# A change to a kernel

A Trainium2 kernel in Tile. Each change is traced through the code before it is run; then its result is given, and at the end why.

## The inputs

From the reference program:

~~~python
D_MODEL = 1024
BATCH = 1
SEQ = 2048
DEPTH = 1
DEC_BATCH = 8
DEC_SEQ = 4
PAST_LEN = 16384
PAGE_SIZE = 128
D_MIX = D_MODEL
D_RWKV = D_MIX // 2
D_POOL = D_MIX - D_RWKV
HEAD_SIZE = 64
N_HEADS = D_RWKV // HEAD_SIZE
D_DECAY_LORA = 64
D_AAA_LORA = 64
POOL_WINDOWS = (2, 4, 8, 16)
N_POOL_GROUPS = len(POOL_WINDOWS)
POOL_GROUP = D_POOL // N_POOL_GROUPS
POOL_BUF = max(POOL_WINDOWS) - 1
D_SHIFT = 3 * D_RWKV + D_DECAY_LORA + D_AAA_LORA
D_IN = D_SHIFT + D_RWKV + 2 * D_POOL
NORM_EPS = 1e-6
GN_EPS = 64e-5
L2_EPS = 1e-12
kernel_name = "hymba_rwkv7_pool_decode_step"
_drawn_inputs = setup_inputs
def setup_inputs(seed: int = 0) -> dict:
    key = jax.random.key(seed)
    ks = jax.random.split(key, 24)
    n = jax.random.normal
    L = DEPTH
    return {
        "x_prompt": n(ks[0], (BATCH, SEQ, D_MODEL), jnp.float32),
        "x_sample": n(ks[1], (DEC_BATCH, DEC_SEQ, D_MODEL), jnp.float32),
        "state_shift": n(ks[2], (L, DEC_BATCH, D_SHIFT), jnp.float32),
        "state_wkv": 0.3 * n(ks[3], (L, DEC_BATCH, N_HEADS, HEAD_SIZE, HEAD_SIZE), jnp.float32),
        "state_pool": n(ks[4], (L, DEC_BATCH, POOL_BUF, D_POOL), jnp.float32),
        "norm_w": 1.0 + 0.05 * n(ks[5], (L, D_MODEL), jnp.float32),
        "w_in": n(ks[6], (L, D_MODEL, D_IN), jnp.float32) * D_MODEL ** -0.5,
        "mu_shift": jax.random.uniform(ks[7], (L, D_SHIFT), jnp.float32),
        "w_decay_b": 0.1 * n(ks[8], (L, D_DECAY_LORA, D_RWKV), jnp.float32) * D_DECAY_LORA ** -0.5,
        "w0": n(ks[9], (L, D_RWKV), jnp.float32),
        "w_aaa_b": 0.5 * n(ks[10], (L, D_AAA_LORA, D_RWKV), jnp.float32) * D_AAA_LORA ** -0.5,
        "a0": 0.1 * n(ks[11], (L, D_RWKV), jnp.float32),
        "k_k": 0.85 + 0.1 * n(ks[12], (L, D_RWKV), jnp.float32),
        "k_a": 1.0 + 0.1 * n(ks[13], (L, D_RWKV), jnp.float32),
        "r_k": 0.1 * n(ks[14], (L, N_HEADS, HEAD_SIZE), jnp.float32),
        "gn_w": 1.0 + 0.05 * n(ks[15], (L, D_RWKV), jnp.float32),
        "gn_b": 0.02 * n(ks[16], (L, D_RWKV), jnp.float32),
        "pool_w": n(ks[17], (L, N_POOL_GROUPS, POOL_GROUP, POOL_GROUP), jnp.float32) * POOL_GROUP ** -0.5,
        "pool_scale": 0.5 + 0.1 * n(ks[18], (L, D_POOL), jnp.float32),
        "w_out": n(ks[19], (L, D_MIX, D_MODEL), jnp.float32) * D_MIX ** -0.5,
        "norm_f": 1.0 + 0.05 * n(ks[20], (D_MODEL,), jnp.float32),
    }
def setup_inputs(seed=0):
    import zlib
    import numpy as np
    out = dict(_drawn_inputs(seed))
    spreads = {}
    factors = {'w_decay_b': 4.87, 'gn_w': 3.021, 'gn_b': 7.329}
    for name, (base, spread) in spreads.items():
        noise = np.random.default_rng([zlib.crc32(name.encode()), seed]).standard_normal(out[name].shape)
        drawn = base * np.exp(spread * noise) if base else spread * noise
        out[name] = __import__('jax').numpy.asarray(drawn.astype(out[name].dtype))
    for name, factor in factors.items():
        out[name] = (out[name] * factor).astype(out[name].dtype)
    return out
~~~

## The kernel

This version passes the check below. Parts that the changes do not touch are left out, as marked.

~~~python
import math
from contextlib import ExitStack
import concourse.bass as bass
import concourse.tile as tile
from concourse import mybir
from concourse.masks import make_identity
from concourse._compat import with_exitstack
F32 = mybir.dt.float32
F32R = mybir.dt.float32r
I32 = mybir.dt.int32
AF = mybir.ActivationFunctionType
ALU = mybir.AluOpType
P = 128
T = 2048
D = 1024
G = 512
NG = T // G
KC = D // P
NPAIR = 4
CH = 64
NCH = G // CH
NM = 25
DECAY_C = math.exp(-0.5)
NORM_EPS = 1e-6
GN_EPS = 64e-5
L2_EPS = 1e-12
WINS = (2, 4, 8, 16)
SB, ST = 8, 4
NS = SB * ST
XB = 12
MU, NW, W0, A0, KK, KA, RK, GW, GB, PSC, NPAR = 0, 13, 21, 25, 29, 33, 37, 41, 45, 49, 53
def rsqrt_newton(nc, pool, out, v, shape, nm, iters=3):
    u = pool.tile(shape, F32, tag="nwt", name=f"nwt_{nm}", bufs=2)
    nc.vector.tensor_scalar(out=out.bitcast(I32), in0=v.bitcast(I32), scalar1=1, scalar2=None,
                            op0=ALU.logical_shift_right)
    nc.vector.tensor_scalar(out=out.bitcast(I32), in0=out.bitcast(I32), scalar1=-1, scalar2=0x5F3759DF,
                            op0=ALU.mult, op1=ALU.add)
    for _ in range(iters):
        nc.vector.tensor_tensor(out=u, in0=out, in1=out, op=ALU.mult)
        nc.vector.scalar_tensor_tensor(out=u, in0=u, scalar=-0.5, in1=v, op0=ALU.mult, op1=ALU.mult)
        nc.vector.scalar_tensor_tensor(out=out, in0=u, scalar=1.5, in1=out, op0=ALU.add, op1=ALU.mult)
@with_exitstack
def tile_trunk(ctx, tc, xT, xtok, xsT, xstok, par, w_in, wlora, pool_w, w_out, norm_f, st_shift, st_wkv, st_pool,
               y_p, y_s, nsh_p, nwkv_p, npool_p, nsh_s, nwkv_s, npool_s):
    nc = tc.nc
    V, A, PE, GP = nc.vector, nc.scalar, nc.tensor, nc.gpsimd
    mult, add, sub = ALU.mult, ALU.add, ALU.subtract
    cp = ctx.enter_context(tc.tile_pool(name="cp", bufs=1))
    sb = ctx.enter_context(tc.tile_pool(name="sb", bufs=2))
    ps = ctx.enter_context(tc.tile_pool(name="ps", bufs=1, space=bass.MemoryType.PSUM))
    dr = ctx.enter_context(tc.tile_pool(name="dr", bufs=2, space=bass.MemoryType.DRAM))
    do = ctx.enter_context(tc.tile_pool(name="do", bufs=1, space=bass.MemoryType.DRAM))
    def bank(tag, name, bufs, shape=(P, 512)):
        return ps.tile(list(shape), F32, tag=tag, name=name, bufs=bufs)
    ident = cp.tile([P, P], F32, tag="ident", name="ident")
    make_identity(nc, ident)
    ones = cp.tile([P, P], F32, tag="ones", name="ones")
    GP.memset(ones, 1.0)
    bones = cp.tile([P, P], F32, tag="bones", name="bones")
    GP.memset(bones, 0.0)
    for h in range(2):
        GP.memset(bones[64 * h:64 * h + 64, 64 * h:64 * h + 64], 1.0)
    rmask = cp.tile([P, NCH, CH], F32, tag="rmask", name="rmask")
    GP.memset(rmask, 1.0)
    GP.memset(rmask[:, :, 0:1], 0.0)
    dmask = cp.tile([P, 8, 32], F32, tag="dmask", name="dmask")
    GP.memset(dmask, 0.0)
    dm2 = dmask.rearrange("p m t -> p (m t)")
    for q in range(4):
        GP.memset(dm2[32 * q:32 * q + 32, q::36], 1.0)
    cinv = cp.tile([P, 16], F32, tag="cinv", name="cinv")
    for t in range(16):
        GP.memset(cinv[:, t:t + 1], 1.0 / (t + 1))
    pr = cp.tile([P, NPAR], F32, tag="pr", name="pr")
    nc.sync.dma_start(pr, par)
    om = cp.tile([P, 13], F32, tag="om", name="om")
    V.tensor_scalar(out=om, in0=pr[:, MU:MU + 13], scalar1=-1.0, scalar2=1.0, op0=mult, op1=add)
    h0 = cp.tile([P, 8], F32, tag="h0", name="h0")
    V.tensor_scalar(out=h0, in0=pr[:, W0:W0 + 8], scalar1=0.5, scalar2=None, op0=mult)
    nkk = cp.tile([P, 4], F32, tag="nkk", name="nkk")
    V.tensor_scalar(out=nkk, in0=pr[:, KK:KK + 4], scalar1=-0.5, scalar2=None, op0=mult)
    hka = cp.tile([P, 4], F32, tag="hka", name="hka")
    V.tensor_scalar(out=hka, in0=pr[:, KA:KA + 4], scalar1=0.5, scalar2=None, op0=mult)
    oka = cp.tile([P, 4], F32, tag="oka", name="oka")
    V.tensor_scalar(out=oka, in0=pr[:, KA:KA + 4], scalar1=-0.5, scalar2=1.0, op0=mult, op1=add)
    lw = sb.tile([P, 512], F32, tag="t1", name="lw")
    nc.sync.dma_start(lw, wlora[0])
    lwx = sb.tile([P, 512], F32, tag="t1", name="lwx")
    nc.sync.dma_start(lwx, wlora[1])
    lwh = cp.tile([P, 2, 512], F32R, tag="lwh", name="lwh")
# ... lines 91 to 94 left out
    lwl = cp.tile([P, 512], F32R, tag="lwl", name="lwl")
    V.tensor_tensor(out=lwl[0:64], in0=lw[0:64], in1=lwh[0:64, 0, :].bitcast(F32), op=sub)
    V.tensor_tensor(out=lwl[64:128], in0=lw[64:128], in1=lwh[64:128, 1, :].bitcast(F32), op=sub)
    pw = cp.tile([P, 4, P], F32, tag="pw", name="pw")
    nc.sync.dma_start(pw, pool_w)
    carry = cp.tile([P, 13], F32, tag="carry", name="carry")
    V.memset(carry, 0.0)
    pcarry = cp.tile([P, 4, 15], F32, tag="pcarry", name="pcarry")
    V.memset(pcarry, 0.0)
    sst = cp.tile([P, NPAIR, 2, CH], F32, tag="sst", name="sst")
    V.memset(sst[64:128], 0.0)
    lam2 = []
    for i in range(2):
        l = cp.tile([P, NCH, CH + 1], F32, tag=f"lam{i}", name=f"lam{i}")
        V.memset(l[:, :, 0:1], 1.0)
        lam2.append(l)
    o_d = do.tile([8, P, T], F32, tag="o_d", name="o_d")
    spr = cp.tile([P, NM, NS], F32, tag="spr", name="spr")
    def rstd_of(ss, n, k, nm):
        rs = sb.tile([P, 4], F32, tag="rs", name=f"rs_{nm}")
        sm = sb.tile([P, 4], F32, tag="sm", name=f"sm_{nm}")
        V.tensor_tensor(out=sm[:n, :k], in0=ss[:n, :k, 0], in1=ss[:n, :k, 1], op=add)
        V.tensor_scalar(out=sm[:n, :k], in0=sm[:n, :k], scalar1=1.0 / D, scalar2=NORM_EPS, op0=mult, op1=add)
        rsqrt_newton(nc, sb, rs[:n, :k], sm[:n, :k], [n, k], nm)
        return rs
    def sumsq(x, out, nm):
        j = sb.tile([P, 512], mybir.dt.bfloat16, tag="tmp", name=f"junk_{nm}", bufs=3)
        A.activation(j[:x.shape[0]], x, AF.Square, accum_out=out)
    def split_x(kc, x_kc, rb, hi, lo, nm):
        xn = sb.tile([P, 512], F32, tag="xn", name=f"xn_{nm}_{kc}")
        n = x_kc.shape[-1]
        V.scalar_tensor_tensor(out=xn[:, :n], in0=x_kc, scalar=pr[:, NW + kc:NW + kc + 1], in1=rb, op0=mult, op1=mult)
        xv = xn[:, :n]
        if len(hi.shape) == 3:
            xv = xv.rearrange("p (a b) -> p a b", a=2)
        A.activation(hi, xv, AF.Copy)
        V.tensor_tensor(out=lo, in0=xv, in1=hi.bitcast(F32), op=sub)
    def bcast_rows(rs, cols, n, nm):
        rb = bank("mm", f"rb_{nm}", 2)
        for i in range(cols):
            dg = sb.tile([P, P], F32, tag="sn", name=f"dg_{nm}_{i}")
            V.tensor_scalar(out=dg[:n, :n], in0=ident[:n, :n], scalar1=rs[:n, i:i + 1], scalar2=None, op0=mult)
            PE.matmul(rb[:, i * n:(i + 1) * n], ones[:n, :], dg[:n, :n], start=True, stop=True)
        rbs = sb.tile([P, cols * n], F32, tag=f"rbs{cols}", name=f"rbs_{nm}", bufs=1)
        A.activation(rbs, rb[:, :cols * n], AF.Copy)
        return rbs
    def stats(g, ret):
        def one(rows, n, k, nm):
            ss = sb.tile([P, 4, 2], F32, tag="ss", name=f"ss_{nm}")
            for i in range(k):
                for f in range(2):
                    t = sb.tile([P, 512], F32, tag="xr", name=f"xt_{nm}_{i}_{f}")
                    nc.sync.dma_start(t[:n], rows[i * n:(i + 1) * n, f * 512:(f + 1) * 512])
                    sumsq(t[:n], ss[:n, i, f:f + 1], f"{nm}_{i}_{f}")
                    yield
            rs = rstd_of(ss, n, k, nm)
            yield
            yield
            return bcast_rows(rs, k, n, nm)
        ret["rb"] = yield from one(xtok[g * G:(g + 1) * G, :], P, 4, f"g{g}")
        if g == NG - 1:
            yield
            ret["rbs"] = yield from one(xstok, NS, 1, "s")
            ret["sxr"] = sb.tile([P, KC, NS], F32, tag="sxr", name="sxr", bufs=1)
            nc.sync.dma_start(ret["sxr"], xsT)
    def prep_x(g, st, xs, kcs):
        last = g == NG - 1
        n = G + NS if last else G
        for kc in kcs:
            xr = sb.tile([P, 512], F32, tag="xr", name=f"xr_{g}_{kc}")
            nc.sync.dma_start(xr, xT[kc, :, g * G:(g + 1) * G])
            hi = sb.tile([P, n], F32R, tag="xh", name=f"xh_{g}_{kc}", bufs=XB)
            lo = sb.tile([P, n], F32R, tag="xl", name=f"xl_{g}_{kc}", bufs=XB)
            halves = lambda t: t.rearrange("p (a b) -> p a b", a=2)
            tok = (lambda t: halves(t)[:, :, 0:256]) if last else (lambda t: t)
            split_x(kc, xr, st["rb"], tok(hi), tok(lo), f"g{g}")
            if last:
                split_x(kc, st["sxr"][:, kc, :], st["rbs"], halves(hi)[:, :, 256:272], halves(lo)[:, :, 256:272], "s")
            xs.append((hi, lo))
            yield
    def proj(g, m, xs):
        raw = sb.tile([P, KC, P], F32, tag="wr", name=f"wr_{g}_{m}")
        nc.sync.dma_start(raw, w_in[m])
        hi = sb.tile([P, KC, P], F32R, tag="wh", name=f"wh_{g}_{m}")
        lo = sb.tile([P, KC, P], F32R, tag="wl", name=f"wl_{g}_{m}")
        A.activation(hi, raw, AF.Copy)
        V.tensor_tensor(out=lo, in0=raw, in1=hi.bitcast(F32), op=sub)
        last = g == NG - 1
        segs = []
        w = 272 if last else 512
        for s in range(2 if last else 1):
            pp = bank("pp", f"pp_{g}_{m}_{s}", 2)
            c = slice(s * w, (s + 1) * w)
            for kc in range(KC):
                xh, xl = xs[kc]
                PE.matmul(pp[:, :w], hi[:, kc, :], xh[:, c], start=(kc == 0), stop=False)
                PE.matmul(pp[:, :w], hi[:, kc, :], xl[:, c], start=False, stop=False)
                PE.matmul(pp[:, :w], lo[:, kc, :], xh[:, c], start=False, stop=(kc == KC - 1))
                if kc % (4 if last else 2) == (3 if last else 1):
                    yield
            if last:
                A.activation(spr[:, m, 16 * s:16 * s + 16], pp[:, 256:272], AF.Copy)
                segs.append((pp, 256 * s, 256))
            else:
                segs.append((pp, 0, G))
        return segs
    def shift(g, m, segs, tag, bufs=2):
        t1 = sb.tile([P, 512], F32, tag="t1", name=f"t1_{g}_{m}")
        o = sb.tile([P, 512], F32, tag=tag, name=f"{tag}_{g}_{m}", bufs=bufs)
        mu = pr[:, MU + m:MU + m + 1]
        for pp, a, n in segs:
            e = a + n
            A.activation(t1[:, a:e], pp[:, :n], AF.Identity, scale=om[:, m:m + 1])
            V.scalar_tensor_tensor(out=o[:, a + 1:e], in0=pp[:, 0:n - 1], scalar=mu, in1=t1[:, a + 1:e],
                                   op0=mult, op1=add)
            V.scalar_tensor_tensor(out=o[:, a:a + 1], in0=carry[:, m:m + 1], scalar=mu, in1=t1[:, a:a + 1],
                                   op0=mult, op1=add)
            V.tensor_copy(carry[:, m:m + 1], pp[:, n - 1:n])
        return o
    def lora_in(g, pp):
        xs = shift(g, 12, pp, "tmp", 3)
        sw = sb.tile([P, 512], F32R, tag="sw", name=f"sw_{g}", bufs=1)
        sa = sb.tile([P, 512], F32R, tag="sa", name=f"sa_{g}", bufs=1)
        th = sb.tile([P, 512], F32, tag="t1", name=f"lth_{g}")
        A.activation(th[0:64], xs[0:64], AF.Tanh)
        A.activation(sw[0:64], th[0:64], AF.Copy)
        V.tensor_tensor(out=sw[64:128], in0=th[0:64], in1=sw[0:64].bitcast(F32), op=sub)
        A.activation(sa[64:128], xs[64:128], AF.Copy)
        V.tensor_tensor(out=sa[0:64], in0=xs[64:128], in1=sa[64:128].bitcast(F32), op=sub)
        return sw, sa
    def lora_out(g, j, w, st):
        z = bank("mm", f"z_{g}_{j}_{w}", 2)
        c = slice(j * P, (j + 1) * P)
        PE.matmul(z, lwh[:, w, c], st, start=True, stop=False)
        r = slice(64 * w, 64 * w + 64)
        PE.matmul(z, lwl[r, c], st[r], start=False, stop=True)
        t = sb.tile([P, 512], F32, tag=f"th{w}", name=f"th{w}_{g}_{j}", bufs=1)
        A.activation(t, z, AF.Tanh, scale=0.5, bias=h0[:, 4 * w + j:4 * w + j + 1])
        return t
    def gate(g, m, segs, tag):
        t1 = sb.tile([P, 512], F32, tag="t1", name=f"gt_{g}_{m}")
        sg = sb.tile([P, 512], F32, tag=tag, name=f"{tag}_{g}_{m}", bufs=2 if tag == "sg" else 1)
        for pp, a, n in segs:
            A.activation(t1[:, a:a + n], pp[:, :n], AF.Tanh, scale=0.5)
            V.scalar_tensor_tensor(out=sg[:, a:a + n], in0=t1[:, a:a + n], scalar=1.0, in1=pp[:, :n], op0=add, op1=mult)
        return sg
    def c3(ap):
        return ap.rearrange("p (c t) -> p c t", t=CH)
    alive = [0]
    lanes = {"prod": [], "solve": [], "chain": [], "x": [], "tail": []}
    def step(lane, n=1):
        q = lanes[lane]
        for _ in range(n):
            if not q:
                return
            try:
                next(q[0])
            except StopIteration:
                q.pop(0)
    def drain(lane):
        while lanes[lane]:
            step(lane)
    def run(gen):
        for i, _ in enumerate(gen):
            step("prod")
            step("solve")
            step("chain", 2)
            step("x")
            step("tail")
    def pair_front(g, j, xs, lst, u):
        nm = f"{g}_{j}"
        sw, sa = lst
        ths = lora_out(g, j, 0, sw)
        tha = lora_out(g, j, 1, sa)
        V.tensor_scalar(out=ths, in0=ths, scalar1=0.5, scalar2=0.5, op0=mult, op1=add)
        cs = sb.tile([P, 512], F32, tag="cs", name=f"cs_{nm}", bufs=1)
        V.tensor_tensor_scan(out=cs, data0=rmask.rearrange("p c t -> p (c t)"), data1=ths, initial=0.0,
                             op0=mult, op1=add)
        lam = lam2[(g * NPAIR + j) % 2]
        A.activation(lam[:, :, 1:], c3(cs), AF.Exp, scale=-DECAY_C)
        A.activation(cs, cs, AF.Exp, scale=DECAY_C)
        lc = sb.tile([P, 2, NCH], F32, tag="lc", name=f"lc_{nm}", bufs=3)
        for h in range(2):
            A.activation(lc[64:128, h, :], lam[64 * h:64 * h + 64, :, CH], AF.Copy)
        u["lc"] = lc
        k = shift(g, 4 + j, (yield from proj(g, 4 + j, xs)), "kps", 1)
        while alive[0] >= 2:
            for l in ("prod", "solve", "chain"):
                step(l)
        alive[0] += 1
        AR = sb.tile([P, 2, NCH, P], F32, tag="AR", name=f"AR_{nm}")
        BK = sb.tile([P, 2, NCH, P], F32, tag="BK", name=f"BK_{nm}", bufs=1)
        kk2 = sb.tile([P, 512], F32, tag="tmp", name=f"kk2_{nm}", bufs=3)
        A.activation(kk2, k, AF.Square, scale=pr[:, KK + j:KK + j + 1])
        V.scalar_tensor_tensor(out=AR[:, 1, :, 0:64], in0=c3(k), scalar=pr[:, KK + j:KK + j + 1],
                               in1=lam[:, :, 0:CH], op0=mult, op1=mult)
        V.tensor_tensor(out=cs, in0=k, in1=cs, op=mult)
        ab = sb.tile([P, 512], F32, tag="tmp", name=f"ab_{nm}", bufs=3)
        A.activation(ab, tha, AF.Identity, scale=nkk[:, j:j + 1], bias=nkk[:, j:j + 1])
        V.tensor_tensor(out=BK[:, 1, :, 64:128], in0=c3(cs), in1=c3(ab), op=mult)
        A.activation(tha, tha, AF.Identity, scale=hka[:, j:j + 1], bias=oka[:, j:j + 1])
        V.tensor_tensor(out=BK[:, 1, :, 0:64], in0=c3(cs), in1=c3(tha), op=mult)
        nc.sync.dma_start(BK[64:128, 0], BK[0:64, 1])
        sq = bank("mm", f"sq_{nm}", 2)
        PE.matmul(sq, bones, kk2, start=True, stop=True)
        sqs = sb.tile([P, 512], F32, tag="tmp", name=f"sqs_{nm}", bufs=3)
        A.activation(sqs, sq, AF.Copy)
        dS = dr.tile([2, 2, NCH, 32], F32, tag="dS", name=f"dS_{nm}")
        for h in range(2):
            for b in range(2):
                nc.sync.dma_start(dS[b, h:h + 1],
                                    sqs[64 * h:64 * h + 1].rearrange("p (c b t) -> p b c t", b=2, t=32)[:, b])
        r = shift(g, j, (yield from proj(g, j, xs)), "rps", 1)
        V.tensor_tensor(out=AR[:, 1, :, 64:128], in0=c3(r), in1=lam[:, :, 1:], op=mult)
        nc.sync.dma_start(AR[64:128, 0], AR[0:64, 1])
        prod = sb.tile([P, 512], F32, tag="tmp", name=f"prod_{nm}", bufs=3)
        V.scalar_tensor_tensor(out=c3(prod), in0=AR[:, 1, :, 64:128], scalar=pr[:, RK + j:RK + j + 1],
                               in1=BK[:, 1, :, 0:64], op0=mult, op1=mult)
        u.update(AR=AR, BK=BK, dS=dS)
        lanes["prod"].append(products(g, j, u))
        v = shift(g, 8 + j, (yield from proj(g, 8 + j, xs)), "vps", 2)
        u["v"] = v
        bo = bank("mm", f"bo_{nm}", 2)
        PE.matmul(bo, bones, prod, start=True, stop=True)
        bv = sb.tile([P, 512], F32, tag="bv", name=f"bv_{nm}")
        V.tensor_tensor(out=bv, in0=bo, in1=v, op=mult)
        u["bv"] = bv
        u["sg"] = gate(g, 13 + j, (yield from proj(g, 13 + j, xs)), "sg")
    def products(g, j, u):
        nm = f"{g}_{j}"
        AR, BK = u["AR"], u["BK"]
        for _ in range(2):
            yield
        HT = sb.tile([P, 2, NCH, 64], F32, tag="HT", name=f"HT_{nm}")
        BKt = sb.tile([P, 2, NCH, 64], F32, tag="BKt", name=f"BKt_{nm}")
        for c2 in range(NCH // 2):
            pa = bank("pa", f"pa_{nm}_{c2}", 1, (P, 2, 2, P))
            for h in range(2):
                for c in range(2):
                    cc = 2 * c2 + c
                    PE.matmul(pa[:, h, c, :], BK[64:128, h, cc, :], AR[64:128, h, cc, :], start=True, stop=True)
            cr = slice(2 * c2, 2 * c2 + 2)
            A.activation(HT[0:64, :, cr, :], pa[64:128, :, :, 0:64], AF.Copy)
            A.activation(HT[64:128, :, cr, :], pa[64:128, :, :, 64:128], AF.Copy)
            A.activation(AR[0:64, :, cr, :], pa[0:64], AF.Copy)
            yield
        v = AR[0:64].rearrange("p h c (s t) -> p (h c) s t", s=2)
        GP.affine_select(out=v, in_=v, pattern=[[0, 2 * NCH], [1, 2], [1, 64]], compare_op=ALU.is_ge, fill=0.0,
                         base=-1, channel_multiplier=-1)
        v = HT[64:128].rearrange("p h c t -> p (h c) t")
        GP.affine_select(out=v, in_=v, pattern=[[0, 2 * NCH], [1, 64]], compare_op=ALU.is_ge, fill=0.0,
                         base=0, channel_multiplier=-1)
        for h in range(2):
            tr = bank("tr", f"trb_{nm}_{h}", 1, (P, NCH, 64))
            for c in range(NCH):
                PE.transpose(tr[:, c, :], BK[64:128, h, c, :], ident[64:128, 64:128])
            A.activation(BKt[:, h], tr, AF.Copy)
            yield
        u.update(HT=HT, BKt=BKt)
        lanes["solve"].append(solve(g, j, u))
    def solve(g, j, u):
        nm = f"{g}_{j}"
        HT, dS = u["HT"], u["dS"]
        dA = dr.tile([2, 16, 32, 32], F32, tag="dA", name=f"dA_{nm}")
        TT = HT.rearrange("i h c t -> i (h c) t")
        for b in range(2):
            nc.sync.dma_start(dA[b].rearrange("p i t -> i p t"), TT[32 * b:32 * b + 32, :, 32 * b:32 * b + 32])
        L = sb.tile([P, 32, 32], F32, tag="L", name=f"L_{nm}", bufs=1)
        a2 = sb.tile([P, 32], F32, tag="a2", name=f"a2_{nm}")
        for q in range(4):
            nc.sync.dma_start(a2[32 * q:32 * q + 32], dS.rearrange("b h c t -> (b h c) t"))
            nc.sync.dma_start(L[32 * q:32 * q + 32], dA.rearrange("b p i t -> (b p) i t"))
        for _ in range(3):
            yield
        V.tensor_scalar(out=a2, in0=a2, scalar1=L2_EPS, scalar2=None, op0=add)
        V.reciprocal(a2, a2)
        V.tensor_tensor(out=L, in0=L, in1=a2.unsqueeze(1).broadcast_to([P, 32, 32]), op=mult)
        X = sb.tile([P, 8, 32], F32, tag="X", name=f"X_{nm}", bufs=1)
        V.tensor_tensor(out=X, in0=dmask, in1=a2.unsqueeze(1).broadcast_to([P, 8, 32]), op=mult)
        for i in range(31):
            n, w = i // 4 + 1, 31 - i
            tm = sb.tile([P, 80], F32, tag="Xt", name=f"Xt_{nm}_{i}")
            tm = tm[:, :n * w].rearrange("p (n w) -> p n w", w=w)
            V.tensor_tensor(out=tm, in0=X[:, :n, i:i + 1].broadcast_to([P, n, w]),
                            in1=L[:, i:i + 1, i + 1:].broadcast_to([P, n, w]), op=mult)
            V.tensor_tensor(out=X[:, :n, i + 1:], in0=X[:, :n, i + 1:], in1=tm, op=add)
            if i % 4 == 3:
                yield
        dX = dr.tile([2, 16, 8, 4, 32], F32, tag="dX", name=f"dX_{nm}")
        for q in range(4):
            nc.sync.dma_start(dX.rearrange("b p m q t -> q (b p) m t")[q], X[32 * q:32 * q + 32])
        GP.memset(TT[32:64, :, 0:32], 0.0)
        for b in range(2):
            nc.sync.dma_start(TT[32 * b:32 * b + 32, :, 32 * b:32 * b + 32],
                                dX[b].rearrange("p m q t -> (m q) p t"))
        for _ in range(3):
            yield
        T11 = sb.tile([32, 16, 32], F32, tag="tmp", name=f"T11_{nm}", bufs=3)
        V.transpose(T11, TT[0:32, :, 0:32])
        yield
        q1 = bank("mm", f"q1_{nm}", 2, (P, 16, 32))
        for p in range(16):
            PE.matmul(q1[32:64, p, :], TT[0:32, p, 32:64], T11[:, p, :], start=True, stop=True)
        qs = sb.tile([64, 16, 32], F32, tag="tmp", name=f"qs_{nm}", bufs=3)
        A.activation(qs[32:64], q1[32:64], AF.Copy)
        yield
        q2 = bank("mm", f"q2_{nm}", 2, (P, 16, 32))
        for p in range(16):
            PE.matmul(q2[0:32, p, :], qs[32:64, p, :], TT[32:64, p, 32:64], start=True, stop=True)
        A.activation(TT[0:32, :, 32:64], q2[0:32], AF.Copy)
        lanes["chain"].append(pair_chain(g, j, u))
    def pair_chain(g, j, u):
        nm = f"{g}_{j}"
        AR, HT, BKt, lc, v = u["AR"], u["HT"], u["BKt"], u["lc"], u["v"]
        Y = bank("py", f"Y_{nm}", 1, (P, NCH // 2, 2, 64))
        def stacks(c2):
            s = sb.tile([P, 2, 2, 2, 64], F32, tag="SV", name=f"SV_{nm}_{c2}")
            tr = bank("tr", f"trv_{nm}_{c2}", 1, (P, 4, 64))
            for c in range(2):
                cc = 2 * c2 + c
                PE.transpose(tr[0:64, 2 * c:2 * c + 2].rearrange("p h v -> p (h v)"),
                             v[:, cc * CH:(cc + 1) * CH], ident)
            A.activation(s[0:64].rearrange("p c h s v -> p (c h) s v"),
                         tr[0:64].unsqueeze(2).broadcast_to([64, 4, 2, 64]), AF.Copy)
            return s
        cur = stacks(0)
        A.activation(cur[64:128, 0, :, 0, :], sst[64:128, j], AF.Copy)
        for cc in range(NCH):
# ... lines 423 to 434 left out
            pc = sb.tile([64, 2, 64], F32, tag="pc", name=f"pc_{nm}_{cc}")
# ... lines 436 to 443 left out
            sn = sb.tile([P, 2, 64], F32, tag="sn", name=f"sn_{nm}_{cc}")[64:128]
            V.tensor_tensor(out=sn, in0=ch[64:128, 2], in1=sv[64:128, :, 0, :], op=add)
            V.tensor_tensor(out=dst, in0=sn, in1=lc[64:128, :, cc:cc + 1].broadcast_to([64, 2, 64]), op=mult)
            yo = slice(64 * c, 64 * c + 64)
            for h in range(2):
                PE.matmul(Y[yo, c2, h, :], AR[:, h, cc, 64:128], sv[:, h, 0, :], start=True, stop=False)
                PE.matmul(Y[yo, c2, h, :], HT[64:128, h, cc, :], sv[64:128, h, 1, :], start=False, stop=True)
            yield
        yield from pair_back(g, j, u, Y)
    def group_norm(Y, yn, n, k, nm):
        bs = sb.tile([P, 8, 6], F32, tag="bs", name=f"bs_{nm}")
        for i in range(k):
            V.bn_stats(out=bs[:n, i, :], in_=Y[:, i, :])
        st = sb.tile([P, 4, 8], F32, tag="st", name=f"st_{nm}")
        mean, dif, var, rs = (st[:n, i, :k] for i in range(4))
        b = bs[:n, :k]
        V.tensor_tensor(out=mean, in0=b[:, :, 1], in1=b[:, :, 4], op=add)
        V.tensor_tensor(out=dif, in0=b[:, :, 1], in1=b[:, :, 4], op=sub)
        V.tensor_tensor(out=var, in0=b[:, :, 2], in1=b[:, :, 5], op=add)
        V.tensor_tensor(out=dif, in0=dif, in1=dif, op=mult)
        V.scalar_tensor_tensor(out=var, in0=dif, scalar=16.0, in1=var, op0=mult, op1=add)
        V.tensor_scalar(out=var, in0=var, scalar1=1.0 / 64, scalar2=GN_EPS, op0=mult, op1=add)
        V.tensor_scalar(out=mean, in0=mean, scalar1=0.5, scalar2=None, op0=mult)
        rsqrt_newton(nc, sb, rs, var, [n, k], nm)
        V.tensor_tensor(out=yn, in0=Y, in1=mean.unsqueeze(2).broadcast_to([n, k, 64]), op=sub)
        V.tensor_tensor(out=yn, in0=yn, in1=rs.unsqueeze(2).broadcast_to([n, k, 64]), op=mult)
    def pair_back(g, j, u, Y):
        nm = f"{g}_{j}"
        yn = sb.tile([P, 8, 64], F32, tag="tmp", name=f"yn_{nm}", bufs=3)
        group_norm(Y.rearrange("p a h v -> p (a h) v"), yn, P, 8, nm)
        for _ in range(3):
            yield
        tr = bank("tr", f"try_{nm}", 1)
        for i in range(4):
            PE.transpose(tr[:, i * P:(i + 1) * P], yn[:, 2 * i:2 * i + 2, :].rearrange("p h v -> p (h v)"), ident)
        o1 = sb.tile([P, 512], F32, tag="o1", name=f"o1_{nm}", bufs=1)
        V.scalar_tensor_tensor(out=o1, in0=tr, scalar=pr[:, GW + j:GW + j + 1], in1=u["bv"], op0=mult, op1=add)
        og = sb.tile([P, 512], F32, tag="og", name=f"og_{nm}", bufs=1)
        V.scalar_tensor_tensor(out=og, in0=o1, scalar=pr[:, GB + j:GB + j + 1], in1=u["sg"], op0=add, op1=mult)
        nc.sync.dma_start(o_d[j, :, g * G:(g + 1) * G], og)
        alive[0] -= 1
    def pool_sums(gi, ext, n, mk):
        w = WINS[gi]
        src, lo, width = ext, 0, 1
        while width < w:
            need = 15 - (w - 2 * width)
            m = 15 + n - need
            dst = mk(m)
            a = need - lo
            V.tensor_tensor(out=dst, in0=src[..., a:a + m], in1=src[..., a - width:a - width + m], op=add)
            src, lo, width = dst, need, 2 * width
        return src
    def pool_group(g, i, xs, nxs, nst):
        nm = f"{g}_{i}"
        w = WINS[i]
        pp = yield from proj(g, 17 + i, xs)
        ue = sb.tile([P, 15 + G], F32, tag="ue", name=f"ue_{nm}", bufs=1)
        V.tensor_copy(ue[:, 0:15], pcarry[:, i, :])
        for q, a, n in pp:
            A.activation(ue[:, 15 + a:15 + a + n], q[:, :n], AF.Copy)
        V.tensor_copy(pcarry[:, i, :], ue[:, G:])
        cnt = [0]
        def mk(m):
            cnt[0] += 1
            t = sb.tile([P, 15 + G], F32, tag="tmp", name=f"us_{nm}_{cnt[0]}", bufs=3)
            return t[:, :m]
        tot = pool_sums(i, ue, G, mk)
        d = sb.tile([P, 512], F32, tag="o1", name=f"d_{nm}", bufs=1)
        if g == 0:
            V.tensor_scalar(out=tot[:, w - 1:], in0=tot[:, w - 1:], scalar1=1.0 / w, scalar2=None, op0=mult)
            V.tensor_tensor(out=tot[:, :w - 1], in0=tot[:, :w - 1], in1=cinv[:, :w - 1], op=mult)
            V.tensor_tensor(out=d, in0=tot, in1=ue[:, 15:], op=sub)
        else:
            V.scalar_tensor_tensor(out=d, in0=tot, scalar=1.0 / w, in1=ue[:, 15:], op0=mult, op1=sub)
        if i == NPAIR - 1 and g < NG - 1:
            drain("x")
            lanes["x"].append(prep_x(g + 1, nst, nxs, range(XB - KC, KC)))
        sg = gate(g, 21 + i, (yield from proj(g, 21 + i, xs)), "th0")
        po = bank("mm", f"po_{nm}", 2)
        PE.matmul(po, pw[:, i, :], d, start=True, stop=True)
        og = sb.tile([P, 512], F32, tag="og", name=f"ogp_{nm}", bufs=1)
        V.scalar_tensor_tensor(out=og, in0=po, scalar=pr[:, PSC + i:PSC + i + 1], in1=sg, op0=mult, op1=mult)
        nc.sync.dma_start(o_d[4 + i, :, g * G:(g + 1) * G], og)
    def b32(ap, k):
        return ap.unsqueeze(2).broadcast_to([P, k, NS])
    slabs = [("BKt", 1024, 2), ("BKt", 1024, 2), ("HT", 1024, 2)]
    slabs += [(t, 512, b) for t, b in (("xn", 2), ("xn", 2), ("t1", 2), ("t1", 2), ("sw", 1), ("sa", 1), ("th0", 1),
                                       ("th1", 1), ("cs", 1), ("rbs4", 1), ("bv", 2), ("bv", 2), ("sg", 2), ("sg", 2),
                                       ("o1", 1), ("og", 1))]
    slab = {"at": 0, "n": 0}
    def F(shape, nm):
        n = math.prod(shape[1:])
        if slab["at"] + n > slab["n"]:
            t, slab["n"], k = slabs.pop(0)
            slab["t"] = sb.tile([P, slab["n"]], F32, tag=t, name="slab_" + nm, bufs=k)
            slab["at"] = 0
        v = slab["t"][:shape[0], slab["at"]:slab["at"] + n]
        slab["at"] += n
        d = "abcd"[:len(shape) - 1]
        if len(shape) == 2:
            return v
        return v.rearrange(f"p ({' '.join(d)}) -> p {' '.join(d)}", **{x: y for x, y in zip(d, shape[1:])})
    def sample(ret):
        seq = lambda ap: ap.rearrange("p m (b t) -> p m b t", t=ST)
        bm = F([32, 2, SB, ST], "s_bm")
        GP.memset(bm, 1.0)
        for s in range(2):
            GP.affine_select(out=bm[:, s], in_=bm[:, s], pattern=[[ST, SB], [1, ST]], compare_op=ALU.is_ge, fill=0.0,
                             base=s - 1, channel_multiplier=-1)
            GP.affine_select(out=bm[:, s], in_=bm[:, s], pattern=[[-ST, SB], [0, ST]], compare_op=ALU.is_ge,
                             fill=0.0, base=0, channel_multiplier=1)
        bq = F([32, SB], "s_bq")
        GP.memset(bq, 1.0)
        GP.affine_select(out=bq, in_=bq, pattern=[[-ST, SB]], compare_op=ALU.is_ge, fill=0.0, base=0,
                         channel_multiplier=1)
        GP.affine_select(out=bq, in_=bq, pattern=[[ST, SB]], compare_op=ALU.is_ge, fill=0.0, base=ST - 1,
                         channel_multiplier=-1)
        yield
# ... lines 562 to 569 left out
        V.tensor_tensor(out=pv, in0=pv, in1=p13, op=sub)
        V.tensor_tensor(out=pv, in0=pv, in1=b32(pr[:, MU:MU + 13], 13), op=mult)
        V.tensor_tensor(out=pv, in0=pv, in1=p13, op=add)
        lw = sb.tile([P, 512], F32, tag="ue", name="s_lw", bufs=1)
# ... lines 574 to 577 left out
        for w in range(2):
# ... lines 579 to 586 left out
            A.activation(t, t, AF.Tanh, scale=0.5)
            th.append(t)
        yield
        ths, tha = th
        V.tensor_scalar(out=ths, in0=ths, scalar1=0.5, scalar2=0.5, op0=mult, op1=add)
        yield
        rm = F([P, 4 * SB, ST], "s_rm")
        GP.memset(rm, 1.0)
        GP.memset(rm[:, :, 0:1], 0.0)
        cs = F([P, 4, NS], "s_cs")
        fl = lambda ap: ap.rearrange("p a b -> p (a b)")
        V.tensor_tensor_scan(out=fl(cs), data0=fl(rm), data1=fl(ths), initial=0.0, op0=mult, op1=add)
# ... lines 599 to 607 left out
        AR = F([P, 4, 2, NS], "s_AR")
        BK = F([P, 4, 2, NS], "s_BK")
        t = F([P, 4, NS], "s_t")
        kk = F([P, 4, NS], "s_kk")
        V.tensor_tensor(out=kk, in0=k, in1=b32(pr[:, KK:KK + 4], 4), op=mult)
        V.tensor_tensor(out=seq(AR[:, :, 0, :]), in0=seq(kk), in1=lam[:, :, :, 0:ST], op=mult)
        V.tensor_tensor(out=seq(AR[:, :, 1, :]), in0=seq(r), in1=lam[:, :, :, 1:], op=mult)
        V.tensor_tensor(out=kk, in0=kk, in1=kk, op=mult)
        V.tensor_tensor(out=cs, in0=k, in1=cs, op=mult)
        V.tensor_tensor(out=t, in0=tha, in1=b32(nkk, 4), op=mult)
        V.tensor_tensor(out=t, in0=t, in1=b32(nkk, 4), op=add)
        V.tensor_tensor(out=BK[:, :, 0, :], in0=cs, in1=t, op=mult)
        V.tensor_tensor(out=t, in0=tha, in1=b32(hka, 4), op=mult)
        V.tensor_tensor(out=t, in0=t, in1=b32(oka, 4), op=add)
        V.tensor_tensor(out=BK[:, :, 1, :], in0=cs, in1=t, op=mult)
        yield
        pd = F([P, 4, NS], "s_pd")
        V.tensor_tensor(out=pd, in0=AR[:, :, 1, :], in1=BK[:, :, 1, :], op=mult)
        V.tensor_tensor(out=pd, in0=pd, in1=b32(pr[:, RK:RK + 4], 4), op=mult)
        bo = bank("mm", "s_bo", 2)
        PE.matmul(bo[:, :4 * NS], bones, fl(pd), start=True, stop=True)
        bv = F([P, 4, NS], "s_bv")
        V.tensor_tensor(out=bv, in0=bo[:, :4 * NS].rearrange("p (j n) -> p j n", n=NS), in1=v, op=mult)
# ... lines 631 to 641 left out
        V.tensor_scalar(out=dd, in0=dn[0:NS, 0:8], scalar1=L2_EPS, scalar2=None, op0=add)
# ... lines 643 to 645 left out
        for s, nm in ((0, "s_Ab"), (1, "s_Ak")):
# ... lines 647 to 652 left out
            V.tensor_tensor(out=a, in0=pa[0:NS],
                            in1=bm.rearrange("p s b t -> p s (b t)").unsqueeze(1).broadcast_to([32, 8, 2, NS]),
                            op=mult)
            am.append(a)
        Ab, Ak = am
        yield
        vt = F([32, 8, 64], "s_vt")
        tr = bank("tr", "s_trv", 1)
# ... lines 661 to 664 left out
        tr = bank("tr", "s_trb", 1, (P, 8, 64))
# ... lines 666 to 671 left out
        for hd in range(8):
            s0 = sb.tile([64, SB, 64], F32, tag="SV", name=f"s_s0_{hd}")
# ... lines 674 to 683 left out
        pp = bank("pa", "s_pp", 1, (P, 8, 64))
        for hd in range(8):
            PE.matmul(pp[0:NS, hd, :], p1m[:, hd, 0, :], ident[0:64, 0:64], start=True, stop=False)
            PE.matmul(pp[0:NS, hd, :], Ak[:, hd, 0, :], vt[:, hd, :], start=False, stop=True)
        d64 = dd.unsqueeze(2).broadcast_to([32, 8, 64])
        P0 = F([32, 8, 64], "s_P0")
        A.activation(P0, pp[0:NS], AF.Copy)
        sa = F([32, 8, 64], "s_sa")
        V.tensor_tensor(out=sa, in0=P0, in1=d64, op=mult)
# ... lines 693 to 700 left out
        Y = bank("py", "s_Y", 1, (P, 8, 64))
# ... lines 702 to 705 left out
        yield
        bq3 = bq.unsqueeze(2).broadcast_to([32, SB, 64])
        for hd in range(8):
            rh = sb.tile([64, SB, 64], F32, tag="vps", name=f"s_rh_{hd}")
            V.tensor_tensor(out=rh[0:32], in0=sa[:, hd:hd + 1, :].broadcast_to([32, SB, 64]), in1=bq3, op=mult)
            V.tensor_tensor(out=rh[32:64], in0=vt[:, hd:hd + 1, :].broadcast_to([32, SB, 64]), in1=bq3, op=mult)
            un = bank("mm", f"s_un{hd}", 2, (P, SB, 64))
            PE.matmul(un[0:64], bt[:, hd, :], rh, start=True, stop=True)
            s0 = sb.tile([64, SB, 64], F32, tag="SV", name=f"s_s1_{hd}")
            nc.sync.dma_start(s0, st_wkv[:, hd])
            V.tensor_tensor(out=s0, in0=un[0:64], in1=s0, op=add)
            V.tensor_tensor(out=s0, in0=s0, in1=lc[:, hd // 2, hd % 2, :].unsqueeze(2).broadcast_to([64, SB, 64]),
                            op=mult)
            nc.sync.dma_start(nwkv_s[:, hd], s0)
# ... lines 720 to 724 left out
        tr = bank("tr", "s_try", 1)
# ... lines 726 to 729 left out
        V.tensor_tensor(out=o4, in0=tr[:, :4 * NS].rearrange("p (j n) -> p j n", n=NS), in1=b32(pr[:, GW:GW + 4], 4),
                        op=mult)
        V.tensor_tensor(out=o4, in0=o4, in1=b32(pr[:, GB:GB + 4], 4), op=add)
        V.tensor_tensor(out=o4, in0=o4, in1=bv, op=add)
# ... lines 734 to 743 left out
        for i in range(4):
            c = [0]
            def mk(m):
                c[0] += 1
                return sb.tile([P, SB, 20], F32, tag="pc", name=f"s_us_{i}_{c[0]}")[:, :, :m]
            ue = ues[i // 2][:, i % 2]
            tot = pool_sums(i, ue, ST, mk)
            d = sb.tile([P, SB, ST], F32, tag="sn", name=f"s_d_{i}")
# ... lines 752 to 754 left out
        V.tensor_tensor(out=og[:, 4:8, :], in0=po[:, :4 * NS].rearrange("p (j n) -> p j n", n=NS),
                        in1=b32(pr[:, PSC:PSC + 4], 4), op=mult)
# ... lines 757 to 762 left out
        V.tensor_tensor(out=og, in0=og, in1=sg, op=mult)
        ret["s"] = og
        yield
    def load_wout():
        out = {}
        spare = [sb.tile([P, n, 512], F32R, tag=t, name="wo1_" + t, bufs=b)
                 for t, n, b in (("BK", 4, 1), ("L", 2, 1), ("HT", 2, 2))]
        spots = [t[:, i, :] for t in spare for i in range(t.shape[1])]
        for n in range(2):
            for c in range(8):
                raw = sb.tile([P, 512], F32, tag="xr", name=f"wo_{c}_{n}")
                nc.sync.dma_start(raw, w_out[c, :, n * 512:(n + 1) * 512])
                if n == 0 or c < XB - 8:
                    hi = sb.tile([P, 512], F32R, tag="xh", name=f"woh_{c}_{n}", bufs=XB)
                    lo = sb.tile([P, 512], F32R, tag="xl", name=f"wol_{c}_{n}", bufs=XB)
                else:
                    hi, lo = spots[2 * (c - XB + 8):2 * (c - XB + 8) + 2]
                A.activation(hi, raw, AF.Copy)
                V.tensor_tensor(out=lo, in0=raw, in1=hi.bitcast(F32), op=sub)
                out[c, n] = (hi, lo)
        return out
    def out_tile(o, res, dst, n, wo, nm):
        hi = sb.tile([P, KC, P], F32R, tag="wh", name=f"oh_{nm}")
        lo = sb.tile([P, KC, P], F32R, tag="wl", name=f"ol_{nm}")
        A.activation(hi[:, :, :n], o, AF.Copy, scale=0.5)
        V.scalar_tensor_tensor(out=lo[:, :, :n], in0=o, scalar=0.5, in1=hi[:, :, :n].bitcast(F32), op0=mult, op1=sub)
        x = sb.tile([P, D], F32, tag="AR", name=f"xo_{nm}")
        nc.sync.dma_start(x[:n], res)
        ss = sb.tile([P, 4, 2], F32, tag="ss", name=f"ss_{nm}")
        for f in range(2):
            pp = bank("pp", f"po_{nm}_{f}", 2)
            for c in range(8):
                wh, wl = wo[c, f]
                PE.matmul(pp[:n], hi[:, c, :n], wh, start=(c == 0), stop=False)
                PE.matmul(pp[:n], hi[:, c, :n], wl, start=False, stop=False)
                PE.matmul(pp[:n], lo[:, c, :n], wh, start=False, stop=(c == 7))
                if c % 2:
                    yield
            V.tensor_tensor(out=x[:n, f * 512:(f + 1) * 512], in0=pp[:n], in1=x[:n, f * 512:(f + 1) * 512], op=add)
            sumsq(x[:n, f * 512:(f + 1) * 512], ss[:n, 0, f:f + 1], f"{nm}_{f}")
        rs = rstd_of(ss, n, 1, nm)
        for f in range(2):
            c = slice(f * 512, (f + 1) * 512)
            V.scalar_tensor_tensor(out=x[:n, c], in0=x[:n, c], scalar=rs[:n, 0:1], in1=nf[f][:n], op0=mult, op1=mult)
        nc.sync.dma_start(dst, x[:n])
    def main():
        st, xs = {}, []
        for _ in stats(0, st):
            pass
        for _ in prep_x(0, st, xs, range(KC)):
            pass
        for g in range(NG):
            nst, nxs = {}, []
            lst = lora_in(g, (yield from proj(g, 12, xs)))
            for j in range(NPAIR):
                if g < NG - 1:
                    if j == 1:
                        lanes["x"].append(stats(g + 1, nst))
                    if j == 3:
                        lanes["x"].append(prep_x(g + 1, nst, nxs, range(XB - KC)))
                yield from pair_front(g, j, xs, lst, {})
                yield from pool_group(g, j, xs, nxs, nst)
            drain("x")
            st, xs = nst, nxs
        drain("prod")
    run(main())
    nc.sync.dma_start(nsh_p, carry)
    nc.sync.dma_start(npool_p, pcarry)
    nf = []
    for f, t in enumerate(("kps", "rps")):
        nf.append(sb.tile([P, 512], F32, tag=t, name=f"nf{f}", bufs=1))
        nc.sync.dma_start(nf[f], norm_f[f * 512:(f + 1) * 512].partition_broadcast(P))
    wo = load_wout()
    og = {}
    def outs():
        for i in range(T // P):
            o = sb.tile([P, KC, P], F32, tag="wr", name=f"oi_{i}")
            if i >= T // P - 4:
                drain("solve")
                while alive[0]:
                    step("chain")
            nc.sync.dma_start(o, o_d[:, :, i * P:(i + 1) * P].rearrange("c p t -> p c t"))
            yield from out_tile(o, xtok[i * P:(i + 1) * P, :], y_p[i * P:(i + 1) * P, :], P, wo, f"o{i}")
            if "s" in og and "done" not in og:
                og["done"] = True
                yield from out_tile(og["s"], xstok, y_s, NS, wo, "os")
        drain("tail")
        if "done" not in og:
            yield from out_tile(og["s"], xstok, y_s, NS, wo, "os")
    def tail():
        drain("solve")
        yield
        while alive[0]:
            yield
        nc.sync.dma_start(nwkv_p, sst[64:128])
        yield from sample(og)
    lanes["tail"] = [tail()]
    run(outs())
def kernel(x_prompt, x_sample, state_shift, state_wkv, state_pool, norm_w, w_in, mu_shift, w_decay_b, w0, w_aaa_b, a0,
           k_k, k_a, r_k, gn_w, gn_b, pool_w, pool_scale, w_out, norm_f):
    import numpy as np
    import concourse.bacc as bacc
    from concourse.bass_utils import run_bass_kernel_spmd
    a = lambda v: np.asarray(v)
    c = np.ascontiguousarray
    xp = a(x_prompt).reshape(T, D)
    xs = a(x_sample).reshape(NS, D)
    vecs = [mu_shift, norm_w, w0, a0, k_k, k_a, r_k, gn_w, gn_b, pool_scale]
    par = c(np.concatenate([a(v).reshape(-1, P) for v in vecs], 0).T)
    wd, wa = a(w_decay_b)[0], a(w_aaa_b)[0]
    ins = {
        "xT": c(xp.T).reshape(KC, P, T),
        "xtok": c(xp),
        "xsT": c(xs.reshape(NS, KC, P).transpose(2, 1, 0)),
        "xstok": c(xs),
        "par": par,
        "w_in": c(a(w_in)[0].reshape(KC, P, NM, P).transpose(2, 1, 0, 3)),
        "wlora": c(np.stack([np.concatenate([wd, wa], 0), np.concatenate([wa, wd], 0)])),
        "pool_w": c(a(pool_w)[0].transpose(1, 0, 2)),
        "w_out": c(a(w_out)[0].reshape(8, P, D)),
        "norm_f": c(a(norm_f)),
        "st_shift": c(a(state_shift)[0].reshape(SB, 13, P).transpose(2, 1, 0)),
        "st_wkv": c(a(state_wkv)[0].transpose(3, 1, 0, 2)),
        "st_pool": c(a(state_pool)[0].reshape(SB, 15, 4, P).transpose(3, 2, 0, 1)),
    }
    outs = {
        "y_p": (T, D), "y_s": (NS, D), "nsh_p": (P, 13), "nwkv_p": (64, NPAIR, 2, 64), "npool_p": (P, 4, 15),
        "nsh_s": (P, 13, SB), "nwkv_s": (64, 8, SB, 64), "npool_s": (P, 4, SB, 15),
    }
    nc = bacc.Bacc("TRN2", target_bir_lowering=False, num_devices=1)
    args = [nc.dram_tensor("in_" + n, v.shape, mybir.dt.from_np(v.dtype), kind="ExternalInput").ap()
            for n, v in ins.items()]
    args += [nc.dram_tensor("out_" + n, s, F32, kind="ExternalOutput").ap() for n, s in outs.items()]
    with tile.TileContext(nc) as tc:
        tile_trunk(tc, *args)
    r = run_bass_kernel_spmd(nc, [{"in_" + n: v for n, v in ins.items()}], core_ids=[0]).results[0]
    g = lambda n: np.asarray(r["out_" + n])
    return (
        g("y_p").reshape(1, T, D),
        g("y_s").reshape(SB, ST, D),
        c(g("nsh_p").T).reshape(1, 1, 13 * P),
        c(g("nwkv_p").transpose(1, 2, 3, 0)).reshape(1, 1, 8, 64, 64),
        c(g("npool_p").transpose(2, 1, 0)).reshape(1, 1, 15, 512),
        c(g("nsh_s").transpose(2, 1, 0)).reshape(1, SB, 13 * P),
        c(g("nwkv_s").transpose(2, 1, 3, 0)).reshape(1, SB, 8, 64, 64),
        c(g("npool_s").transpose(2, 3, 1, 0)).reshape(1, SB, 15, 512),
    )
~~~

## The check

Each version is built for the chip and then run in the instruction-level simulator with its race detector on. The run must end, and the outputs must be finite and agree with the reference within bounds. A version can fail by a data race, a semaphore race, a deadlock, NaN or inf, wrong values, a read of memory that it has not written, or a refusal by the build. The simulator fills memory that was never written with NaN and refuses most reads of bytes that still belong to an earlier tile. Tile gives a tile its slot at its first write; tiles of one tag take their slots in the order in which the code first writes them, while other ready work may be reordered; a deadlock over slots is found when the kernel is built.

## Change 1, to the kernel above

~~~diff
--- before.py
+++ after.py
@@ -894,7 +894,8 @@
             for n, v in ins.items()]
     args += [nc.dram_tensor("out_" + n, s, F32, kind="ExternalOutput").ap() for n, s in outs.items()]
     with tile.TileContext(nc) as tc:
-        tile_trunk(tc, *args)
+        with tc.manual_schedule(engines={mybir.EngineType.DVE}):
+            tile_trunk(tc, *args)
     r = run_bass_kernel_spmd(nc, [{"in_" + n: v for n, v in ins.items()}], core_ids=[0]).results[0]
     g = lambda n: np.asarray(r["out_" + n])
     return (
~~~

### Trace

1. The diff has one hunk, in `kernel`. `tile_trunk(tc, *args)` moves under `with tc.manual_schedule(engines={mybir.EngineType.DVE}):`. No buffer, bank, tag, shape or index changes. By its name and argument, it makes the code's order the order of VectorE's instructions; the other engines stay free. `mybir` is already imported. The semantics of that call are taken from its name.

2. What that order can break: data dependences all point backwards in code order, so they cannot close a cycle. Slots can. If a tag has no other slot free, its new tile is first written before, in code, the old tile's last VectorE read, and a VectorE instruction between them needs the new tile, a fixed VectorE order has no way out. Free order would run the old reads first. So each tag shared across lanes needs its code-order lifetimes checked.

3. Do `xh`/`xl` (12 slots) overflow? During g, 8 are live, and `prep_x(g + 1, ..., range(XB - KC))` takes 4. The last 4 are queued before `proj(g, 24, xs)`. That proj yields after kc=1, 3, 5, 7, and each yield steps `x` once. New kc=4 comes after the last reads of xs[0] and xs[1]; kc=5 needs xs[1], kc=6 xs[2], kc=7 xs[3], all already read. This closes.

4. Does `BK` (1 slot) overflow between pairs? `products` is appended after the r projection. The v, gate and pool projections give 16 ticks, and the next k gives 4 more. `products` has 2+4+2 = 8 yields and ends at its ninth step, so its reads precede the next `BK` write. `AR` is held to two by `while alive[0] >= 2`. Outside `sample`, the banks `mm` and `tr` are written and drained with no yield between. These close.

5. Does `o1` (1 slot) overlap? `d` in `pool_group` lives across four yields, during which `pair_back` could write `o1`. Part of `pair_chain` is left out, so its tick cannot be fixed. The matmul reading `d` is on TensorE, which remains free, so this place alone proves nothing.

6. Now the end. `run(main())` is followed by `load_wout()`, then `run(outs())`. `main` ends with `drain("prod")`, not with a drain of `solve`. How far is the solve of pair (3,3)? Number that pair's ticks: k 1-4, r 5-8, v 9-12, gate 13-16, pool 17-20, pool gate 21-24. In the last group each proj has two segments of two yields, still 4.

7. `products(3,3)` is appended after tick 8: ticks 9 and 10 are bare yields, 11-14 are c2=0..3, 15 and 16 are the two transposes, and tick 17 appends `solve`. The preceding solve needs 16 steps from its own tick 17, ending at tick 32, which is tick 8 here, or earlier if the alive loop stepped it. So solve(3,3) starts no earlier than tick 17. Ticks 17-19 are its three yields; tick 20 runs i=0..3, 21 to 7, 22 to 11, 23 to 15, 24 to 19. Then `main` ends. Rows i=20..30 remain, each with `in1=L[:, i:i + 1, i + 1:]` on VectorE. `L` has `bufs=1` and is live.

8. `load_wout` takes `("L", 2, 1)`, the same tag. `spots` holds BK at 0-3, L at 4-5, HT at 6-7. For n=1, `c < XB - 8` means c<4 uses `xh`/`xl`; c=4 and 5 take the BK spots; c=6 takes `spots[4:6]`, both in L. Then come `A.activation(hi, raw, AF.Copy)`, the new tile's first write, and `V.tensor_tensor(out=lo, in0=raw, in1=hi.bitcast(F32), op=sub)`. `load_wout` has no yield and steps no lane, so all this precedes rows 20..30 in code; those rows come only when `run(outs())` steps or drains the lanes.

9. Does anything release L earlier? Its last reader is row i=30 on VectorE. ScalarE's `hi` for c=6 waits for that release. VectorE's `lo` for c=6 waits for `hi`. Under the new order rows 20..30 wait behind `lo`. That is a closed cycle: `lo` → `hi` → release of L → row 30 → `lo`. In the free order VectorE could run the rows first, so the unmodified kernel escapes.

10. HT at c=7 has similar pressure, but comes later in code. No race or altered value arises from ordering alone. The cycle at c=6 does not depend on timing, so it ranks first; a refusal of the call itself is a small residue. The forecast is a slot deadlock found by the build.

Verdict before the run: it deadlocks (chance of passing: 4 in 100).

### Result

The version deadlocked.

~~~text
DeadlockException: Deadlock detected!
Tile xo_o1_12761 (needed by I-12762, InstDMACopy from kernel.py::790) is waiting for a slot of tag 'AR' of pool 'sb' (bufs=2); all of that tag's slots are held by AR_3_3_11657, xo_o0_12504.
Tile oi_2_12981 (needed by I-12982, InstDMACopy from kernel.py::844) is waiting for a slot of tag 'wr' of pool 'sb' (bufs=2); all of that tag's slots are held by oi_0_12498, oi_1_12755.
Tile trv_3_3_3_12781 (needed by I-12782, InstMatmult from kernel.py::415) is waiting for a slot of tag 'tr' of pool 'ps' (bufs=1); all of that tag's slots are held by trv_3_3_2_12692.
Tile SV_3_3_2_12691 (needed by I-12695, InstActivation from kernel.py::417) is waiting for a slot of tag 'SV' of pool 'sb' (bufs=2); all of that tag's slots are held by SV_3_3_0_12601, SV_3_3_1_12630.
Tile po_o1_0_12764 (needed by I-12765, InstMatmult from kernel.py::796) is waiting for a slot of tag 'pp' of pool 'ps' (bufs=2); all of that tag's slots are held by po_o0_0_12507, po_o0_1_12661.
Tile wo1_L_12408 (needed by I-12492, InstActivation from kernel.py::780) is waiting for a slot of tag 'L' of pool 'sb' (bufs=1); all of that tag's slots are held by L_3_3_12127.
If the tiles on a line above must be live at the same time, raise bufs= for their tag or give some of them another tag.
  line 896, in kernel: with tile.TileContext(nc) as tc:
~~~

## Trying a fix

Step 9 found this cycle: wo1_L_12408 waits for the only L slot, held by L_3_3_12127, in the activation I-12492. The trv, SV, AR, wr and pp lines queue behind that block. The repair must put solve(3,3) before load_wout; draining the lane in main does.

~~~diff
--- before.py
+++ after.py
@@ -826,4 +826,5 @@
             st, xs = nst, nxs
         drain("prod")
+        drain("solve")
     run(main())
     nc.sync.dma_start(nsh_p, carry)
~~~

Rows 20 to 30 now precede the new L tile in VectorE's order, so its release needs nothing later. The wo1_HT tile should take HT_3_2's slot: chain(3,2) starts by tick 8 and needs 14 ticks. chain(3,3) stays in the output phase, about one tick earlier. No space is added. The left-out lines of sample may hide another slot cycle, which is the main remaining risk. Chance of passing: 83 in 100.

The patched version passed the check.

The pass confirms that draining `solve` before `load_wout` cures the deadlock for the check with DVE order kept, and that the left-out lines of `sample` closed no further slot cycle; the patched version was not run on a chip. It moves the rest of solve(3,3) out of the output phase, where `tail` had finished it with `drain("solve")` in the first tick. "The repair must put solve(3,3) before load_wout" is too strong: a separate tag for the weights would also remove the shared slot, if SBUF has room for it, though that was not run.

## Why change 1 failed

The rule comes from the message and the code: with one slot for a tag, the new tile's first write must follow the old tile's last read. An instruction on an engine pinned to code order therefore must not depend on that first write if it stands, on the same engine, before one of those reads or before an instruction that one of those reads needs.

The unmodified kernel had the same lines. VectorE's free order protected it, since the remaining rows could run before `lo`.

On a chip. The build stops while the instructions are being ordered, so no program exists and nothing reaches a chip.

The trace in hindsight. Steps 6 to 9 decided it and hold. The recount agrees: products takes ticks 9 to 17, solve rows reach i=19 at tick 24, eleven rows remain, and `2 * (6 - 12 + 8)` gives 4, the first L spot.

Step 1 guessed what `manual_schedule` means; the deadlock and the pass of the patched version both fit the guess. Step 10's doubt about a refusal of the call is settled, since the build got as far as ordering. Step 5 rested on left-out lines of `pair_chain`; the patched version keeps that place as it was and passes, so it closes no cycle there.

Step 10 is wrong to give HT at c=7 a similar pressure. That tag has two slots, and the chain of pair (3,2), the last reader of HT_3_2, takes 28 steps at two a tick and so ends by tick 21, before `load_wout`. Its slot is free for c=7.

To carry over. When an engine's instructions are pinned to code order, check each tag whose slot is reused while a generator has still to write, on that engine, reads of the old tile or instructions that such reads need. Look for an instruction on the pinned engine, earlier in code, that needs the new tile.
